# A change to a kernel

A Trainium2 kernel in raw Bass. Each change is traced through the code before it is run; then its result is given, and at the end why.

## The inputs

From the reference program:

~~~python
D_MODEL = 1024
BATCH = 1
SEQ = 256
DEPTH = 2
D_FF = 2816
DN_HEADS = 4
DN_HEAD_DIM = 128
DN_KEY_DIM = DN_HEADS * DN_HEAD_DIM
DN_VAL_DIM = DN_HEADS * DN_HEAD_DIM
DN_CONV = 4
DN_CHUNK = 64
CV_CHANNELS = 512
CV_KERNEL = 31
MLA_HEADS = 4
MLA_Q_LORA = 384
MLA_KV_LORA = 256
MLA_NOPE = 128
MLA_ROPE = 64
MLA_V = 128
ATTN_BLOCK = 128
ROPE_THETA = 10000.0
N_BRANCHES = 3
DEEPNORM_ALPHA = (2 * DEPTH) ** 0.25
DEEPNORM_BETA = (8 * DEPTH) ** -0.25
NORM_EPS = 1e-5
IN_SIZES = (DN_KEY_DIM, DN_KEY_DIM, DN_VAL_DIM, DN_VAL_DIM, DN_HEADS, DN_HEADS,
            2 * CV_CHANNELS, MLA_Q_LORA, MLA_KV_LORA, MLA_ROPE, N_BRANCHES * D_MODEL)
D_IN = sum(IN_SIZES)
N_MIXERS = 2
CONV_WIDTH = 3
ATTN_GROUPS = ((128, 1), (512, 4), (2048, 16))
N_GROUPS = len(ATTN_GROUPS)
HEADS_PER_GROUP = 5
HEAD_DIM = 64
ATTN_WIDTH = N_GROUPS * HEADS_PER_GROUP * HEAD_DIM
N_EXPERTS = 8
TOP_K = 2
D_FF_EXPERT = 2816
RMS_EPS = 1e-6
N_EVEN = (DEPTH + 1) // 2
N_ODD = DEPTH // 2
def setup_inputs(seed=0):
    out = dict(first_inputs(seed))
    for name, value in second_inputs(seed + 1).items():
        if name != "x":
            out[name + "_2"] = value
    return out
def setup_inputs(seed=0):
    import zlib
    import numpy as np
    out = dict(_drawn_inputs(seed))
    spreads = {}
    factors = {'b_gate': 8.0,
     'dn_a_log': 2.888,
     'dn_norm_w': 18.223,
     'cv_glu_b': 7.794,
     'cv_dw_b': 6.033,
     'cv_ln_g': 8.0,
     'cv_ln_b': 8.0,
     'cv_b_pw2': 4.579,
     'mla_q_norm_w': 8.0,
     'mla_kv_norm_w': 8.0}
    for name, (base, spread) in spreads.items():
        noise = np.random.default_rng([zlib.crc32(name.encode()), seed]).standard_normal(out[name].shape)
        drawn = base * np.exp(spread * noise) if base else spread * noise
        out[name] = jnp.asarray(drawn.astype(out[name].dtype))
    for name, factor in factors.items():
        out[name] = (out[name] * factor).astype(out[name].dtype)
    return out
~~~

## The kernel

This version passes the check below. Parts that the changes do not touch are left out, as marked.

~~~python
from contextlib import ExitStack
import numpy as np
import concourse.bass as bass
from concourse import mybir
F32 = mybir.dt.float32
F32R = mybir.dt.float32r
I32 = mybir.dt.int32
ALU = mybir.AluOpType
ACT = mybir.ActivationFunctionType
AX = mybir.AxisListType
P = 128
SEQ, D, DEPTH = 256, 1024, 2
TT = SEQ // P
KD = D // P
FF, FSTEP = 2816, 256
NS = FF // FSTEP
FB = FSTEP // P
# ... lines 18 to 22 left out
QB, KVB = QL // P, KVL // P
ALPHA = (2 * DEPTH) ** 0.25
LN_EPS, RMS_EPS, L2_EPS = 1e-5, 1e-6, 1e-6
# ... lines 26 to 31 left out
AH, AD, AG, AJ = 15, 64, 3, 5
AW = AH * AD
# ... lines 34 to 41 left out
LN_LAYER = 3
ROW_GATE, ROW_CONV, ROW_GLU, ROW_DWB, ROW_LNG, ROW_LNB, ROW_PW, ROW_QN, ROW_KVN, ROWS = (
# ... lines 44 to 71 left out
E_WIDTH, E_STEPS = 512, 6
# ... lines 73 to 98 left out
def build(nc, a, out):
    with ExitStack() as ctx:
        def sb(name, shape, dt=F32):
            return ctx.enter_context(nc.sbuf_tensor(name, shape, dt))
        def sem(name):
            return ctx.enter_context(nc.semaphore(name))
        def v3(tile, at, *dims):
            n = int(np.prod(dims))
            piece = tile[:, at:at + n]
            if len(dims) == 1:
                return piece
            names = "abcd"[:len(dims)]
            return piece.rearrange(f"p ({' '.join(names)}) -> p {' '.join(names)}", **dict(zip(names, dims)))
# ... lines 112 to 119 left out
        H = sb("H", [P, TT, D])
        HT = sb("HT", [P, KD, SEQ])
        ffn_tmp = sb("ffn_tmp", [P, 2 * FB * SEQ])
        row_g = sb("row_g", [P, D])
        row_b = sb("row_b", [P, D])
# ... lines 125 to 145 left out
        moments = sb("moments", [P, TT, 2])
        spread = sb("spread", [P, TT, 2])
        small = sb("small", [P, 328])
        arena_at = nc.sbuf_base
        arena = sb("arena", [P, 21552])
# ... lines 151 to 154 left out
        banks = ctx.enter_context(nc.psum_tensor("banks", [P, 8, 512], F32))
        acc = banks[:, 0:4, :].rearrange("p (t n) c -> p t (n c)", t=TT)
# ... lines 157 to 160 left out
        gate_parts, up_parts, down_parts = parts(6144, 2048, KD, FSTEP), parts(10240, 2048, KD, FSTEP), parts(14336, 2048, FB, D)
        x_parts, unit_parts = parts(2048, 2048, KD, SEQ), parts(0, 512, FB, SEQ)
        last_down_parts, last_unit_parts = parts(6144, 2048, FB, D), parts(10240, 512, FB, SEQ)
# ... lines 164 to 227 left out
        x_norm = v3(arena, 0, TT, D)
# ... lines 229 to 231 left out
        conv_o = v3(arena, 8224, KD, SEQ)
# ... lines 233 to 240 left out
        a_oT = v3(arena, 9728, KD, SEQ)
# ... lines 242 to 257 left out
        gate_row = row_g
# ... lines 259 to 282 left out
        gate_done, up_done, down_done = sem("gate_done"), sem("up_done"), sem("down_done")
        gate_high, up_high, down_high = sem("gate_high"), sem("up_high"), sem("down_high")
        gate_low, up_low, down_low = sem("gate_low"), sem("up_low"), sem("down_low")
        x_high, x_low = sem("x_high"), sem("x_low")
        unit_ready, unit_high = sem("unit_ready"), sem("unit_high")
        silu_done, act_ready, mod_used = sem("silu_done"), sem("act_ready"), sem("mod_used")
        mod_summed, mod_col_done = sem("mod_summed"), sem("mod_col_done")
        panel_in = [sem("panel0_in"), sem("panel1_in")]
        panel_used = sem("panel_used")
        norm_in, param_in = sem("norm_in"), sem("param_in")
        var_ready, std_ready, norm_done = sem("var_ready"), sem("std_ready"), sem("norm_done")
        turned, ht_ready = sem("turned"), sem("ht_ready")
# ... lines 295 to 313 left out
        y_done, y_merged = sem("y_done"), sem("y_merged")
        lora_var, lora_std, lora_norm, lora_turned, lora_ready = (
            sem("lora_var"), sem("lora_std"), sem("lora_norm"), sem("lora_turned"), sem("lora_ready"))
        up_pair, up_taken, qv_done, v_taken, q_rotated = sem("up_pair"), sem("up_taken"), sem("qv_done"), sem("v_taken"), sem("q_rotated")
# ... lines 318 to 324 stand in the diff
        a_pT_done, a_pT_ready, a_o_done, a_o_ready = sem("a_pT_done"), sem("a_pT_ready"), sem("a_o_done"), sem("a_o_ready")
        a_oT_done, a_oT_ready = sem("a_oT_done"), sem("a_oT_ready")
# ... lines 327 to 334 left out
        def expert_done(i, name, before=False):
# ... lines 336 to 338 left out
        def _(sp):
# ... lines 340 to 343 left out
            def gate_load(gate, n, s):
                sp.wait_ge(gate_low, n + s + 1)
                sp.dma_start(gate_w[:], gate[:, :, columns(s % NS if isinstance(s, int) else s)]).then_inc(gate_in, 16)
            def up_load(up, n, s):
                sp.wait_ge(up_low, n + s + 1)
                sp.dma_start(up_w[:], up[:, :, columns(s % NS if isinstance(s, int) else s)]).then_inc(up_in, 16)
            def down_load(down, n, s):
                sp.wait_ge(down_low, n + s + 1)
# ... lines 352 to 380 left out
            def panel_load(pieces, use, parity, l=None):
                sp.wait_ge(panel_used, use + 1)
                at = 0
                for name, r0, nr, c0, cols in pieces:
                    k = -(-nr // P)
                    src = a[name][bass.ds(l, 1), r0:r0 + nr, c0:c0 + cols] if l is not None else a[name][0:1, r0:r0 + nr, c0:c0 + cols]
                    if nr % P:
                        dst = panel[parity][0:nr, at:at + cols]
                        src = src.rearrange("o p n -> p (o n)")
                    else:
                        dst = v3(panel[parity], at, k, cols)
                        src = src.rearrange("o (k p) n -> p (o k) n", p=P)
                    sp.dma_start(dst, src).then_inc(panel_in[parity], 16)
                    at += k * cols
            def norm_loads(which, l):
                sp.dma_start(row_g[:], row(a[which + "_g"][bass.ds(l, 1), :])).then_inc(norm_in, 16)
                sp.dma_start(row_b[:], row(a[which + "_b"][bass.ds(l, 1), :])).then_inc(norm_in, 16)
# ... lines 398 to 423 left out
            with sp.Fori(0, DEPTH) as l:
                n = l * FFN_LAYER
                mod = a["mod_w_2"][bass.ds(l, 1)]
# ... lines 427 to 447 left out
            def expert_fetch(i, name, sources):
# ... lines 449 to 452 left out
                src = source[:, c.start // P:c.stop // P, :] if name[0] == "d" else source[:, :, c]
                sp.dma_start(expert_tile(name), src).then_inc(expert_in[E_SLOT[name]], 16)
            first = expert(0)
# ... lines 456 to 469 left out
            for t in range(TT):
                sp.wait_ge(out_ready, t + 1)
                sp.dma_start(out[0, t * P:(t + 1) * P, :], H[:, t, :]).then_inc(stored, 16)
# ... lines 473 to 530 left out
        mm = nc.tensor.matmul
# ... lines 532 to 534 left out
        def split_mm(out, w, x, start, stop):
            mm(out, w[0], x[0], start=start, stop=False)
            mm(out, w[0], x[1], start=False, stop=False)
            return mm(out, w[1], x[0], start=False, stop=stop)
        def ffn_in(bank, weights):
            for f in range(FB):
                for k in range(KD):
                    last = split_mm(banks[:, bank, f * SEQ:(f + 1) * SEQ], [w[:, k, f * P:(f + 1) * P] for w in weights],
                                    [v[:, k, :] for v in x_parts], k == 0, k == KD - 1)
            return last
        def ffn_gate(pe, n, s, ffn_in=ffn_in):
            pe.wait_ge(gate_low, n + s + 2)
            pe.wait_ge(silu_done, n + s + 1)
            ffn_in(4, gate_parts).then_inc(gate_done, 1)
        def ffn_up(pe, n, s, ffn_in=ffn_in):
# ... lines 550 to 564 stand in the diff
            ffn_gate(pe, n, 0)
            ffn_up(pe, n, 0)
# ... lines 567 to 577 stand in the diff
                for t in range(TT):
                    last = mm(banks[:, 6 + b // 4, (b % 4) * P:(b % 4 + 1) * P], x_norm[:, t, b * P:(b + 1) * P], pick[:, t, :],
                              start=t == 0, stop=t == TT - 1)
            last.then_inc(gathered, 1)
        def expert_in_pe(pe, i, name, bank, before=False):
# ... lines 583 to 594 left out
        def expert_turn_pe(pe, s, step):
# ... lines 596 to 598 left out
            last.then_inc(turned, 1)
        def expert_down_pe(pe, i, s, step):
            pe.wait_ge(expert_lo, E_BASE + expert_done(i, f"d{s}"))
            pe.wait_ge(act_ready, step + 1)
            w = expert_parts(f"d{s}")
            blocks = expert_cols(s) // P
            for c in range(2):
# ... lines 606 to 608 left out
                if s == E_STEPS - 1 and c == 0:
                    last.then_inc(down_done, 1)
            last.then_inc(expert_used, 1)
        def expert_pe(pe, i, final=False):
# ... lines 613 to 649 left out
        def turn_h(pe, done):
            for t in range(TT):
                pe.wait_ge(norm_done, done + t + 1)
                for half in range(2):
# ... lines 654 to 656 left out
                    last.then_inc(turned, 1)
        act_fn = nc.scalar.activation
        def panel_high(act, n, s, landed_, done, tile, weights, high):
            act.wait_ge(landed_, (n + s) * 16 + 16)
            act.wait_ge(done, n + s + 1)
            for half in halves(tile):
                act_fn(weights[0][:, half, :], tile[:, half, :], ACT.Copy).then_inc(high, 1)
        def halves(tile):
            k = tile.shape[1] // 2
            return slice(0, k), slice(k, 2 * k)
# ... lines 667 to 675 left out
        def turned_act(act, before):
            for t in range(TT):
                act.wait_ge(turned, before + 2 * t + 2)
                act_fn(x_parts[0][:, :, t * P:(t + 1) * P], turned_tile(t), ACT.Copy).then_inc(x_high, 1)
        def x_high_act(act, x=x_parts, width=SEQ):
            act.drain()
            for half in halves(HT):
                act_fn(x[0][:, half, :], HT[:, half, 0:width], ACT.Copy).then_inc(x_high, 1)
        def silu_act(act, n, s, width):
            act.wait_ge(gate_done, n + s + 2)
            act.wait_ge(unit_ready, n + s + 1)
            act_fn(ffn_tmp[:, 0:width], banks[:, 4, 0:width], ACT.Silu).then_inc(silu_done, 1)
        def ffn_act(act, n):
            def step(s, final=False):
# ... lines 690 to 697 left out
                act_fn((last_unit_parts if final else unit_parts)[0], act_t, ACT.Copy).then_inc(unit_high, 1)
# ... lines 699 to 702 left out
        def expert_high_act(act, i, name):
# ... lines 704 to 707 left out
            tile, high = expert_tile(name), expert_high(name)
            for half in halves(tile):
                act_fn(high[:, half, :], tile[:, half, :], ACT.Copy).then_inc(expert_hi, 1)
        def expert_silu_act(act, i, s, step, width):
            act.wait_ge(expert_used, E_BASE + expert_done(i, f"g{s}"))
            act.wait_ge(unit_ready, step + 1)
            act_fn(ffn_tmp[:, 0:width], banks[:, 4, 0:width], ACT.Silu).then_inc(silu_done, 1)
        def expert_unit_act(act, s, step):
            blocks = expert_cols(s) // P
            act.wait_ge(turned, E_TURNED + step + 1 - E_AT)
            act_fn(slot_unit_parts[0][:, 0:blocks, :], banks[:, 3, 0:blocks * P].rearrange("p (f c) -> p f c", f=blocks),
                   ACT.Copy).then_inc(unit_high, 1)
        def expert_act(act, i, weigh_act, gathered_act, slots_act, last=False):
# ... lines 721 to 730 left out
            final = E_STEPS - 1
# ... lines 732 to 737 left out
            expert_unit_act(act, final, at + final)
            if not last:
                expert_high_act(act, i, "u0")
            slots_act(i)
            if not last:
# ... lines 743 to 750 stand in the diff
                act.wait_ge(turned, before + i + 1)
                act_fn(HT[:, 4 * half:4 * half + 4, t * P:(t + 1) * P],
                       banks[:, (6, 4)[t] + half, :].rearrange("p (b c) -> p b c", b=4), ACT.Copy).then_inc(ht_ready, 1)
        tt, ts, stt = nc.vector.tensor_tensor, nc.vector.tensor_scalar, nc.vector.scalar_tensor_tensor
# ... lines 755 to 765 left out
        def panel_low(dve, n, s, high, tile, weights, low):
            for i, half in enumerate(halves(tile)):
                dve.wait_ge(high, (n + s) * 2 + i + 1)
# ... lines 769 to 776 left out
        def x_low_vec(dve, f, x=x_parts, width=SEQ):
            for i, half in enumerate(halves(HT)):
                dve.wait_ge(x_high, f * 2 + i + 1)
                tt(x[1][:, half, :], HT[:, half, 0:width], x[0][:, half, :].bitcast(F32), ALU.subtract).then_inc(x_low, 1)
        def turned_vec(dve, f):
            for t in range(TT):
                c = slice(t * P, (t + 1) * P)
                dve.wait_ge(x_high, f * 2 + t + 1)
                tt(x_parts[1][:, :, c], turned_tile(t), x_parts[0][:, :, c].bitcast(F32), ALU.subtract).then_inc(x_low, 1)
        def unit_vec(dve, n, s, width):
            dve.wait_ge(silu_done, n + s + 2)
            dve.wait_ge(up_done, n + s + 2)
            tt(v3(ffn_tmp, FB * SEQ, width), ffn_tmp[:, 0:width], banks[:, 5, 0:width], ALU.mult).then_inc(unit_ready, 1)
        def ffn_vec(dve, n, m=None):
            def step(s, final=False):
                if not final:
                    gate_vec(dve, n, s + 1)
                if m is not None and not final:
                    mod_vec(dve, m, s + 1, bass.ds(s * MOD_COLS + MOD_COLS, MOD_COLS))
                elif m is not None:
# ... lines 797 to 806 stand in the diff
                dve.wait_ge(unit_high, n + s + 1)
                tt(units[1], act_t, units[0].bitcast(F32), ALU.subtract).then_inc(act_ready, 1)
            up_vec(dve, n, 0)
            if m is not None:
                mod_vec(dve, m, 0, slice(0, MOD_COLS))
            with dve.Fori(0, NS - 1) as s:
                step(s)
            step(NS - 1, True)
        def expert_low_vec(dve, i, name):
            tile, rest, high = expert_tile(name), expert_tile(name, True), expert_high(name)
# ... lines 817 to 820 left out
        def expert_unit_vec(dve, i, s, step, width):
            dve.wait_ge(silu_done, step + 2)
            dve.wait_ge(expert_used, E_BASE + expert_done(i, f"u{s}"))
            tt(ffn_tmp[:, E_WIDTH:E_WIDTH + width], ffn_tmp[:, 0:width], banks[:, 5, 0:width], ALU.mult).then_inc(unit_ready, 1)
        def expert_rest_vec(dve, s, step):
            blocks = expert_cols(s) // P
            dve.wait_ge(unit_high, step + 1)
            tt(slot_unit_parts[1][:, 0:blocks, :], banks[:, 3, 0:blocks * P].rearrange("p (f c) -> p f c", f=blocks),
               slot_unit_parts[0][:, 0:blocks, :].bitcast(F32), ALU.subtract).then_inc(act_ready, 1)
        def expert_vec(dve, i, last=False):
# ... lines 831 to 839 left out
            final = E_STEPS - 1
            expert_rest_vec(dve, final - 1, at + final - 1)
            expert_low_vec(dve, i, f"d{final}")
            expert_unit_vec(dve, i, final, at + final, expert_cols(final))
# ... lines 844 to 846 left out
            expert_rest_vec(dve, final, at + final)
            if not last:
# ... lines 849 to 876 stand in the diff
                return panel[use % 2]
# ... lines 878 to 881 left out
            def project(tile, c, bank, half):
                for k in range(KD):
                    last = mm(bank[:, half * SEQ:(half + 1) * SEQ], tile[:, k, c:c + P], HT[:, k, :], start=k == 0, stop=k == KD - 1)
                return last
            def projection(use, first_pair):
                tile = v3(panel_ready(use), 0, KD, PANEL)
                for j in range(2):
# ... lines 889 to 892 left out
                    if j == 1:
                        pe.drain().then_inc(panel_used, 1)
# ... lines 895 to 914 left out
            pe.drain().then_inc(panel_used, 1)
# ... lines 916 to 919 left out
            pe.drain().then_inc(panel_used, 1)
# ... lines 921 to 926 left out
            pe.drain().then_inc(panel_used, 1)
# ... lines 928 to 1031 left out
            for c in range(4):
# ... lines 1033 to 1042 left out
                src = v_new if c else u_tok
# ... lines 1044 to 1057 left out
            pe.drain().then_inc(panel_used, 1)
# ... lines 1059 to 1067 left out
            pe.drain().then_inc(panel_used, 1)
# ... lines 1069 to 1090 left out
            for j in range(4):
                pe.wait_ge(y_merged, l * 12 + 4 + j + 1)
                src, w, kb = (cqT, uq_h, QB) if j < 2 else (ckvT, ukv_h, KVB)
# ... lines 1094 to 1099 left out
            pe.drain().then_inc(panel_used, 1)
# ... lines 1101 to 1120 left out
            for h in range(HEADS):
                for i in range(3):
                    src = first_s[:, h, :] if i == 0 else second_s[:, h, (i - 1) * P:i * P]
# ... lines 1124 to 1132 left out
            tile = v3(panel_ready(17), 0, HEADS, D)
            pe.wait_ge(mo_ready, l + 1)
            for j in range(4):
                out_pairs(tile, moT, HEADS, j, 2, mo_ready, l + 1)
# ... lines 1137 to 1151 stand in the diff
            def flat(ap):
                return ap.rearrange("p a b -> p (a b)")
            def gate_pair(i):
                act.wait_ge(pair_done, l * 22 + i)
                for half in range(2):
                    b = 2 * (i - 11) + half
                    last = act_fn(gates[:, b, :], banks[:, 4 + i % 4, half * SEQ:(half + 1) * SEQ], ACT.Sigmoid,
                                  bias=pcol[:, ROW_GATE + b:ROW_GATE + b + 1])
# ... lines 1160 to 1167 left out
            for i in range(6, 10):
                act.wait_ge(pair_done, l * 22 + i + 1)
                for half in range(2):
                    b = 2 * (i - 6) + half
                    dst = glu_a[:, b, :] if b < CB else glu_s[:, b - CB, :]
                    last = act_fn(dst, banks[:, 4 + i % 4, half * SEQ:(half + 1) * SEQ], ACT.Identity if b < CB else ACT.Sigmoid,
                                  bias=pcol[:, ROW_GLU + b:ROW_GLU + b + 1])
# ... lines 1175 to 1198 left out
            act_fn(soft_n, soft_n, ACT.Ln, bias=1.0).then_inc(gate_log, 1)
            act.wait_ge(tok_var, l + 1)
            act_fn(tok_sum, tok_sum, ACT.Sqrt, bias=L2_EPS).then_inc(tok_std, 1)
# ... lines 1202 to 1253 left out
            for b in range(CB):
                last = act_fn(cvT[:, b, :], banks[:, 6 + b // 2, (b % 2) * SEQ:(b % 2 + 1) * SEQ], ACT.Silu,
                              scale=pcol[:, ROW_LNG + b:ROW_LNG + b + 1], bias=pcol[:, ROW_LNB + b:ROW_LNB + b + 1])
# ... lines 1257 to 1299 left out
        def mixer_vec(dve, l):
# ... lines 1301 to 1320 left out
            for j in range(TAPS):
                dve.drain()
                for b in range(CB):
                    w = dwcol[:, CB * j + b:CB * j + b + 1]
                    src = glu_pad[:, b, 2 + j:2 + j + SEQ]
# ... lines 1326 to 1436 left out
            for c in range(4):
# ... lines 1438 to 1457 left out
                last.then_inc(y_merged, 1)
# ... lines 1459 to 1471 left out
            def merge(j, first_y, first_gate):
# ... lines 1473 to 1476 left out
                tt(m, m, branch, ALU.add).then_inc(y_merged, 1)
# ... lines 1478 to 1501 left out
            for j in range(2):
                src = banks[:, 4 + 3 * j, 0:SEQ].rearrange("p (h c) -> p h c", h=2)
                tt(first_s[:, j::2, :], src, mask, ALU.add)
                src = banks[:, 5 + j, :].rearrange("p (h c) -> p h c", h=2)
# ... lines 1506 to 1513 left out
            nc.vector.reciprocal(s_sum, s_sum)
            dve.drain()
            tt(first_s, first_s, wide(s_sum[:, 0:4], HEADS, P), ALU.mult)
# ... lines 1517 to 1523 stand in the diff
        PAIRS, TAKEN = DEPTH * 22, DEPTH * 23
        @block.tensor
        def _(pe):
            for s in (gate_done, up_done, down_done):
                pe.drain().then_inc(s, 1)
            pe.drain().then_inc(panel_used, 2)
# ... lines 1530 to 1537 left out
            with pe.Fori(0, DEPTH) as l:
# ... lines 1539 to 1543 left out
                mixer_pe(pe, l)
                turn_h(pe, l * 6 + 4)
# ... lines 1546 to 1558 stand in the diff
                last.then_inc(grow_done, 1)
                pe.wait_ge(ht_ready, 4 * (DEPTH + 1 + j))
                pe.wait_ge(grow_ready, j + 1)
            def panel_ready(use):
                pe.wait_ge(panel_in[use % 2], landed_second(use))
                return panel[use % 2]
            norm_pe(0)
            for use in range(6):
                tile = v3(panel_ready(use), 0, KD, PANEL)
                for j in range(2):
# ... lines 1569 to 1571 left out
                    for half in range(2):
                        c = (2 * j + half) * P
                        for k in range(KD):
                            last = mm(banks[:, 4 + i % 4, half * SEQ:(half + 1) * SEQ], tile[:, k, c:c + P], HT[:, k, :],
                                      start=k == 0, stop=k == KD - 1)
                    last.then_inc(pair_done, 1)
                pe.drain().then_inc(panel_used, 1)
# ... lines 1579 to 1591 stand in the diff
            for i in range(12):
                use, t = 8 + i // 2, i % 2
                cols = min(PANEL, 2 * AW - PANEL * (i // 2)) if i < 8 else AW // 2
                tile = v3(panel_ready(use), 0, KD, cols)
                if i >= 4:
                    pe.wait_ge(pair_taken, TAKEN + 8 + i - 3)
                for k in range(KD):
                    last = mm(banks[:, 4 + i % 4, 0:cols], HT[:, k, t * P:(t + 1) * P], tile[:, k, :], start=k == 0, stop=k == KD - 1)
                last.then_inc(pair_done, 1)
                if t == 1:
                    pe.drain().then_inc(panel_used, 1)
# ... lines 1603 to 1638 left out
            for q in range(4):
                for half in range(2):
                    b = 2 * q + half
                    n = min(P, AW - b * P)
                    for t in range(TT):
# ... lines 1644 to 1659 stand in the diff
                    last = mm(banks[:, 6, t * NE:(t + 1) * NE], HT[:, k, t * P:(t + 1) * P], router[:, k, :], start=k == 0, stop=k == KD - 1)
            last.then_inc(route_done, 1)
# ... lines 1662 to 1679 left out
        def _(act):
# ... lines 1681 to 1685 left out
            act_fn(small[:, 320:324], banks[:, 0, 160:164], ACT.Copy).then_inc(col_ready, 1)
# ... lines 1687 to 1689 left out
            with act.Fori(0, DEPTH) as l:
# ... lines 1691 to 1694 left out
                std_act(act, l * LN_LAYER + 1, 4 * LN_EPS)
                ht_act(act, l * 12 + 4)
                mixer_act(act, l)
                std_act(act, l * LN_LAYER + 2, LN_EPS)
                gate_act(act, n + NS, 0)
                turned_act(act, l * 12 + 8)
# ... lines 1701 to 1712 stand in the diff
                    for half in range(2):
                        b = 2 * q + half
# ... lines 1715 to 1720 stand in the diff
                last.then_inc(grow_ready, 1)
            norm_act(0)
            for i in range(8):
# ... lines 1724 to 1732 stand in the diff
                act.wait_ge(pair_done, PAIRS + 12 + i + 1)
                use, t = i // 2, i % 2
                cols = min(PANEL, 2 * AW - PANEL * use) if i < 8 else AW // 2
                dst = a_qk[:, t, use * PANEL:use * PANEL + cols] if i < 8 else a_v[:, t, (use - 4) * cols:(use - 3) * cols]
                act_fn(dst, banks[:, 4 + i % 4, 0:cols], ACT.Copy).then_inc(pair_taken, 1)
# ... lines 1738 to 1753 left out
            for q in range(4):
                act.wait_ge(a_oT_done, q + 1)
                blocks_act(a_oT, 4 + q, q).then_inc(a_oT_ready, 1)
# ... lines 1757 to 1759 left out
            def gathered_act(i):
                act.wait_ge(gathered, i + 1)
                for b in range(KD):
                    last = act_fn(HT[:, b, 0:P], banks[:, 6 + b // 4, (b % 4) * P:(b % 4 + 1) * P], ACT.Identity,
                                  scale=mod_scale[:, b:b + 1], bias=mod_col[:, 72 + b:73 + b])
                last.then_inc(x_ready, 1)
                x_high_act(act, slot_x_parts, P)
            def slots_act(i):
                act.wait_ge(down_done, i + FFNS * NS + 2)
                act_fn(slot_out[:, 0:512], banks[:, 0, :], ACT.Copy)
                act.wait_ge(expert_used, E_BASE + expert_done(i, "d5"))
                act_fn(slot_out[:, 512:D], banks[:, 1, :], ACT.Copy).then_inc(slots_taken, 1)
            def weigh_act(i):
                act.wait_ge(weigh_turned, i + 1)
                act_fn(weighT.rearrange("p t c -> p (t c)"), banks[:, 2, 0:SEQ], ACT.Copy).then_inc(weigh_taken, 1)
# ... lines 1775 to 1786 left out
        def _(dve):
# ... lines 1788 to 1790 left out
            dve.drain().then_inc(norm_done, TT)
# ... lines 1792 to 1827 left out
            with dve.Fori(0, DEPTH) as l:
                n = l * FFN_LAYER
# ... lines 1830 to 1864 stand in the diff
            for i in range(4):
                two = slice(2 * i, 2 * i + 2)
                dve.wait_ge(pair_done, PAIRS + 8 + i + 1)
                tt(v_pad[:, two, 4:260], banks[:, 4 + i, :].rearrange("p (a b) -> p a b", a=2), c_conv[:, two, :], ALU.mult)
                for j in range(3):
                    dve.drain()
                    for b in (2 * i, 2 * i + 1):
                        w = misc_col[:, 8 + 8 * j + b:9 + 8 * j + b]
                        if j == 0:
                            ts(conv_o[:, b, :], v_pad[:, b, 2:2 + SEQ], w, None, ALU.mult)
                        else:
                            stt(conv_o[:, b, :], v_pad[:, b, 2 + j:2 + j + SEQ], w, conv_o[:, b, :], ALU.mult, ALU.add)
# ... lines 1877 to 1890 stand in the diff
                src = a_qk[:, t, :].rearrange("p (h c) -> p h c", c=AD)
# ... lines 1892 to 1895 left out
                x1, x2 = src[:, :, 0:HALF], src[:, :, HALF:]
# ... lines 1897 to 1937 left out
            for t in range(TT):
                for i, heads in enumerate((8, AH - 8)):
                    c = slice(8 * i * AD, (8 * i + heads) * AD)
# ... lines 1941 to 1948 stand in the diff
            nc.vector.memset(experts_sum, 0.0)
# ... lines 1950 to 1953 left out
            def first_largest(src, top, hot):
                nc.vector.tensor_reduce(top, src, AX.X, ALU.max)
# ... lines 1956 to 2052 left out
            with dve.Fori(0, last_item) as i:
# ... lines 2054 to 2057 left out
                dve.drain()
            expert_vec(dve, last_item, True)
# ... lines 2060 to 2071 stand in the diff
        'cv_w_pw2', 'cv_b_pw2', 'mla_q_norm_w', 'mla_w_uq', 'mla_kv_norm_w', 'mla_w_ukv', 'mla_w_o', 'w_out', 'ln2_g',
        'ln2_b', 'ffn2_w_gate', 'ffn2_w_up', 'ffn2_w_down', 'ln3_g', 'ln3_b', 'c_2', 'positions_2', 'mod_w_2',
# ... lines 2074 to 2090 left out
~~~

## The check

Each version is built for the chip and then run in the instruction-level simulator with its race detector on. The run must end, and the outputs must be finite and agree with the reference within bounds. A version can fail by a data race, a semaphore race, a deadlock, NaN or inf, wrong values, a read of memory that it has not written, or a refusal by the build. The simulator fills memory that was never written with NaN and refuses most reads of bytes that still belong to an earlier tile. The race detector takes semaphore waits and drains, with what follows from them, as order. Queue order serves between TensorE's matmuls and transposes, except in the row-tile case below; on another engine it does not order a compute instruction's write after an earlier compute instruction's read, whatever the distance. It also counts as data races, when nothing orders them, two engines on one PSUM bank and 32-partition quadrant, reads included; two matmuls from different row tiles of one tiling mode into one bank and quadrant; and two Pool instructions in which different Q7 cores both read or both write the same 16 partitions, the cores being counted from each operand's start partition. A wait on an engine's compute instruction covers its earlier compute instructions. Most reads of SBUF or PSUM bytes last written under another tensor's name are refused, padding included.

## Change 1, to the kernel above

~~~diff
--- before.py
+++ after.py
@@ -318,7 +318,7 @@
         rot_turned, rot_ready = sem("rot_turned"), sem("rot_ready")
         score_done, max_ready, exp_ready, prob_ready = sem("score_done"), sem("max_ready"), sem("exp_ready"), sem("prob_ready")
         probT_done, probT_ready, mo_done, mo_ready = sem("probT_done"), sem("probT_ready"), sem("mo_done"), sem("mo_ready")
-        mix_done = sem("mix_done")
+        mix_done, tile_done = sem("mix_done"), sem("tile_done")
         diag_ready, grow_done, grow_ready, conv_ready = sem("diag_ready"), sem("grow_done"), sem("grow_ready"), sem("conv_ready")
         a_rotated, a_turned, a_qk_ready = sem("a_rotated"), sem("a_turned"), sem("a_qk_ready")
         a_scored, a_masked, a_max, a_exp = sem("a_scored"), sem("a_masked"), sem("a_max"), sem("a_exp")
@@ -550,15 +550,29 @@
             pe.wait_ge(up_low, n + s + 2)
             pe.wait_ge(unit_ready, n + s + 1)
             ffn_in(5, up_parts).then_inc(up_done, 1)
+        def down_block(units, weights, f, t, start, stop):
+            for c in range(2):
+                last = split_mm(banks[:, 2 * t + c, :], [u[:, f, t * P:(t + 1) * P] for u in units],
+                                [w[:, f, c * 512:(c + 1) * 512] for w in weights], start, stop)
+            return last
+        def ffn_down_last(pe, n):
+            for t in range(TT):
+                for s, units, weights in ((NS - 2, unit_parts, down_parts), (NS - 1, last_unit_parts, last_down_parts)):
+                    if t == 0:
+                        pe.wait_ge(down_low, n + s + 2)
+                        pe.wait_ge(act_ready, n + s + 1)
+                    for f in range(FB):
+                        last = down_block(units, weights, f, t, False, s == NS - 1 and f == FB - 1)
+                    if t == TT - 1:
+                        last.then_inc(down_done, 1)
+                    elif s == NS - 1:
+                        last.then_inc(tile_done, 1)
         def ffn_down(pe, n, s, first=False, final=False, units=unit_parts, weights=down_parts, width=SEQ):
             pe.wait_ge(down_low, n + s + 2)
             pe.wait_ge(act_ready, n + s + 1)
             for f in range(FB):
                 for t in range(width // P):
-                    for c in range(2):
-                        last = split_mm(banks[:, 2 * t + c, :], [u[:, f, t * P:(t + 1) * P] for u in units],
-                                        [w[:, f, c * 512:(c + 1) * 512] for w in weights],
-                                        first and f == 0, final and f == FB - 1)
+                    last = down_block(units, weights, f, t, first and f == 0, final and f == FB - 1)
             last.then_inc(down_done, 1)
         def ffn_pe(pe, n, f):
             pe.wait_ge(x_low, f * 2 + 2)
@@ -567,11 +581,13 @@
             ffn_gate(pe, n, 1)
             ffn_up(pe, n, 1)
             ffn_down(pe, n, 0, first=True)
-            with pe.Fori(2, NS) as s:
+            with pe.Fori(2, NS - 1) as s:
                 ffn_gate(pe, n, s)
                 ffn_up(pe, n, s)
                 ffn_down(pe, n, s - 1)
-            ffn_down(pe, n, NS - 1, final=True, units=last_unit_parts, weights=last_down_parts)
+            ffn_gate(pe, n, NS - 1)
+            ffn_up(pe, n, NS - 1)
+            ffn_down_last(pe, n)
         def gather_pe(pe, i):
             pe.wait_ge(pick_ready, i + 1)
             for b in range(KD):
@@ -743,8 +759,9 @@
                 expert_high_act(act, i + 1, "g1")
                 expert_silu_act(act, i, 0, at + E_STEPS, E_WIDTH)
         def std_act(act, m, eps):
-            act.wait_ge(var_ready, m)
-            act_fn(spread[:, :, 0], moments[:, :, 1], ACT.Sqrt, bias=eps).then_inc(std_ready, 1)
+            for t in range(TT):
+                act.wait_ge(var_ready, m * TT - TT + t + 1)
+                act_fn(spread[:, t, 0:1], moments[:, t, 1:2], ACT.Sqrt, bias=eps).then_inc(std_ready, 1)
         def ht_act(act, before):
             for i in range(4):
                 t, half = i // 2, i % 2
@@ -797,10 +814,10 @@
                     mod_vec(dve, m, NS, slice(NS * MOD_COLS, 3 * D))
                     dve.drain().then_inc(mod_summed, 1)
                 dve.drain()
-                unit_vec(dve, n, s, FB * SEQ)
                 if final:
                     panel_low(dve, n, s, down_high, down_w, last_down_parts, down_low)
-                else:
+                unit_vec(dve, n, s, FB * SEQ)
+                if not final:
                     up_vec(dve, n, s + 1)
                     down_vec(dve, n, s)
                 units = last_unit_parts if final else unit_parts
@@ -849,28 +866,28 @@
                 expert_low_vec(dve, i, "u0")
                 expert_low_vec(dve, i + 1, "g1")
                 expert_unit_vec(dve, i, 0, at + E_STEPS, E_WIDTH)
-        def layer_norm(dve, m, scale, mod=None):
-            for t in range(TT):
+        def layer_norm(dve, m, scale, whole, mod=None):
+            for t in range(TT):
+                if t == 0:
+                    dve.wait_ge(tile_done, m)
+                else:
+                    dve.wait_ge(*whole)
                 stt(H[:, t, :], H[:, t, :], scale, acc[:, t, :], ALU.mult, ALU.add)
-            dve.drain()
-            for t in range(TT):
+                dve.drain()
                 for half in range(2):
                     nc.vector.bn_stats(stats[:, t, half, :], H[:, t, half * 512:(half + 1) * 512])
-            dve.drain()
-            for t in range(TT):
+                dve.drain()
                 nc.vector.bn_aggr(moments[:, t, :], stats[:, t, :, :])
-            dve.drain().then_inc(var_ready, 1)
-            dve.wait_ge(norm_in, m * 32)
-            for t in range(TT):
+                dve.drain().then_inc(var_ready, 1)
+                dve.wait_ge(norm_in, m * 32)
                 stt(H[:, t, :], H[:, t, :], moments[:, t, 0:1], row_g[:], ALU.subtract, ALU.mult)
-            dve.wait_ge(std_ready, m)
-            nc.vector.reciprocal(spread[:, :, 1], spread[:, :, 0])
-            dve.drain()
-            for t in range(TT):
-                stt(H[:, t, :], H[:, t, :], spread[:, t, 1:2], row_b[:], ALU.mult, ALU.add).then_inc(norm_done, 1)
-                if t == 0 and mod is not None:
+                dve.wait_ge(std_ready, m * TT - TT + t + 1)
+                nc.vector.reciprocal(spread[:, t, 1:2], spread[:, t, 0:1])
+                dve.drain()
+                if t == 1 and mod is not None:
                     dve.wait_ge(mod_col_done, mod + 1)
                     tt(mod_col[:, bass.ds(mod * 24, 24)], banks[:, 4, 0:24], mod_bias[:, bass.ds(mod * 24, 24)], ALU.add)
+                stt(H[:, t, :], H[:, t, :], spread[:, t, 1:2], row_b[:], ALU.mult, ALU.add).then_inc(norm_done, 1)
         def mixer_pe(pe, l):
             def panel_ready(use):
                 pe.wait_ge(panel_in[use % 2], l * LANDED_LAYER[use % 2] + landed(use))
@@ -1137,15 +1154,17 @@
             pe.drain().then_inc(panel_used, 1)
             for i in range(2):
                 tile = v3(panel_ready(18 + i), 0, 4, D)
-                for k in range(4):
-                    if k % 2 == 0:
-                        pe.wait_ge(y_merged, l * 12 + 8 + (4 * i + k) // 2 + 1)
-                    for t in range(TT):
+                for t in range(TT):
+                    for k in range(4):
+                        if t == 0 and k % 2 == 0:
+                            pe.wait_ge(y_merged, l * 12 + 8 + (4 * i + k) // 2 + 1)
                         for c in range(2):
                             last = mm(banks[:, 2 * t + c, :], merged[:, 4 * i + k, t * P:(t + 1) * P], tile[:, k, c * 512:(c + 1) * 512],
                                       start=i == 0 and k == 0, stop=i == 1 and k == 3)
-                pe.drain().then_inc(panel_used, 1)
+                    if i == 1 and t == 0:
+                        last.then_inc(tile_done, 1)
             pe.drain().then_inc(mix_done, 1)
+            pe.drain().then_inc(panel_used, 2)
         def mixer_act(act, l):
             def copy(out, src):
                 return act_fn(out, src, ACT.Copy)
@@ -1517,7 +1536,6 @@
             tt(second_s, second_s, wide(s_sum[:, 4:8], HEADS, SEQ), ALU.mult).then_inc(prob_ready, 1)
             for j in range(4):
                 merge(j, 8, 2 * KD)
-            dve.wait_ge(mix_done, l + 1)
         NORMS = DEPTH * LN_LAYER
         FFN2 = DEPTH * FFN_LAYER
         FFNS = 2 * DEPTH + 1
@@ -1546,13 +1564,14 @@
                 ffn_pe(pe, n + NS, l * 2 + 1)
                 mod_pe(pe, l * 2 + 1)
             def norm_pe(j):
-                pe.wait_ge(norm_done, 2 * (NORMS + 2 + j))
-                for q in range(4):
-                    for half in range(2):
-                        b = 2 * q + half
-                        for t in range(TT):
+                for t in range(TT):
+                    pe.wait_ge(norm_done, 2 * (NORMS + 1 + j) + t + 1)
+                    for q in range(4):
+                        for half in range(2):
+                            b = 2 * q + half
                             last = turn(banks[:, 4 + q, half * SEQ + t * P:half * SEQ + (t + 1) * P], x_norm[:, t, b * P:(b + 1) * P])
-                    last.then_inc(turned, 1)
+                        if t == TT - 1:
+                            last.then_inc(turned, 1)
                 pe.wait_ge(diag_ready, j + 1)
                 for i in range(2):
                     last = mm(banks[:, i, :], ones[:], diag[:, 4 * i:4 * i + 4, :].rearrange("p b c -> p (b c)"), start=True, stop=True)
@@ -1579,13 +1598,15 @@
             pe.wait_ge(conv_ready, 1)
             for i in range(2):
                 tile = v3(panel_ready(6 + i), 0, 4, D)
-                for k in range(4):
-                    for t in range(TT):
+                for t in range(TT):
+                    for k in range(4):
                         for c in range(2):
-                            mm(banks[:, 2 * t + c, :], conv_o[:, 4 * i + k, t * P:(t + 1) * P], tile[:, k, c * 512:(c + 1) * 512],
-                               start=i == 0 and k == 0, stop=i == 1 and k == 3)
-                pe.drain().then_inc(panel_used, 1)
+                            last = mm(banks[:, 2 * t + c, :], conv_o[:, 4 * i + k, t * P:(t + 1) * P], tile[:, k, c * 512:(c + 1) * 512],
+                                      start=i == 0 and k == 0, stop=i == 1 and k == 3)
+                    if i == 1 and t == 0:
+                        last.then_inc(tile_done, 1)
             pe.drain().then_inc(mix_done, 1)
+            pe.drain().then_inc(panel_used, 2)
             norm_pe(1)
             ffn_pe(pe, FFN2, FFNS - 1)
             norm_pe(2)
@@ -1644,16 +1665,17 @@
                         last = turn(banks[0:n, 4 + q, half * SEQ + t * P:half * SEQ + (t + 1) * P], a_o[:, t, b * P:b * P + n])
                 last.then_inc(a_oT_done, 1)
             pe.wait_ge(a_oT_ready, 4)
-            for i in range(2):
-                tile = v3(panel_ready(14 + i), 0, 4, D)
-                for k in range(4):
-                    n = min(P, AW - (4 * i + k) * P)
-                    for t in range(TT):
-                        for c in range(2):
-                            mm(banks[:, 2 * t + c, :], a_oT[0:n, 4 * i + k, t * P:(t + 1) * P], tile[0:n, k, c * 512:(c + 1) * 512],
-                               start=i == 0 and k == 0, stop=i == 1 and k == 3)
-                pe.drain().then_inc(panel_used, 1)
+            tiles = [v3(panel_ready(14 + i), 0, 4, D) for i in range(2)]
+            for t in range(TT):
+                for k in range(KD):
+                    n = min(P, AW - k * P)
+                    for c in range(2):
+                        last = mm(banks[:, 2 * t + c, :], a_oT[0:n, k, t * P:(t + 1) * P], tiles[k // 4][0:n, k % 4, c * 512:(c + 1) * 512],
+                                  start=k == 0, stop=k == KD - 1)
+                if t == 0:
+                    last.then_inc(tile_done, 1)
             pe.drain().then_inc(mix_done, 1)
+            pe.drain().then_inc(panel_used, 2)
             norm_pe(3)
             for t in range(TT):
                 for k in range(KD):
@@ -1701,12 +1723,12 @@
                 ffn_act(act, n + NS)
                 std_act(act, l * LN_LAYER + 3, 4 * LN_EPS)
             def rms_act(j):
-                act.wait_ge(var_ready, NORMS + 1 + j)
                 for t in range(TT):
-                    act_fn(x_norm[:, t, :], H[:, t, :], ACT.Square, accum_out=moments[:, t, 1:2])
-                act.drain()
-                act_fn(spread[:, :, 0], moments[:, :, 1], ACT.Sqrt, scale=1.0 / D, bias=RMS_EPS).then_inc(std_ready, 1)
-            def norm_act(j):
+                    act.wait_ge(var_ready, (NORMS + j) * TT + t + 1)
+                    act_fn(x_norm[:, TT - 1, :], H[:, t, :], ACT.Square, accum_out=moments[:, t, 1:2])
+                    act.drain()
+                    act_fn(spread[:, t, 0:1], moments[:, t, 1:2], ACT.Sqrt, scale=1.0 / D, bias=RMS_EPS).then_inc(std_ready, 1)
+            def norm_act(j, high=False):
                 rms_act(j)
                 for q in range(4):
                     act.wait_ge(turned, 4 * (NORMS + j) + q + 1)
@@ -1715,6 +1737,10 @@
                         last = act_fn(HT[:, b, :], banks[:, 4 + q, half * SEQ:(half + 1) * SEQ], ACT.Identity,
                                       scale=mod_scale[:, b:b + 1], bias=mod_col[:, 24 * j + b:24 * j + b + 1])
                     last.then_inc(ht_ready, 1)
+                    if high and q % 2:
+                        half = halves(HT)[q // 2]
+                        act.drain()
+                        act_fn(x_parts[0][:, half, :], HT[:, half, :], ACT.Copy).then_inc(x_high, 1)
                 act.wait_ge(grow_done, j + 1)
                 for i in range(2):
                     last = act_fn(gate_row[:, i * 512:(i + 1) * 512], banks[:, i, :], ACT.Copy)
@@ -1724,9 +1750,9 @@
                 act.wait_ge(pair_done, PAIRS + i + 1)
                 dst = b_conv if i < 4 else c_conv
                 act_fn(dst[:, 2 * (i % 4):2 * (i % 4) + 2, :], banks[:, 4 + i % 4, :].rearrange("p (a b) -> p a b", a=2), ACT.Copy).then_inc(pair_taken, 1)
-            norm_act(1)
+            act.wait_ge(mix_done, DEPTH + 1)
             gate_act(act, FFN2, 0)
-            x_high_act(act)
+            norm_act(1, True)
             ffn_act(act, FFN2)
             norm_act(2)
             for i in range(12):
@@ -1830,35 +1856,39 @@
                 gate_vec(dve, n, 0)
                 turned_vec(dve, l * 2)
                 ffn_vec(dve, n, l * 2)
-                dve.wait_ge(down_done, n + NS + 1)
-                layer_norm(dve, l * LN_LAYER + 1, 2 * ALPHA, l * 2)
+                layer_norm(dve, l * LN_LAYER + 1, 2 * ALPHA, (down_done, n + NS + 1), l * 2)
                 mixer_vec(dve, l)
-                layer_norm(dve, l * LN_LAYER + 2, ALPHA)
+                layer_norm(dve, l * LN_LAYER + 2, ALPHA, (mix_done, l + 1))
                 gate_vec(dve, n + NS, 0)
                 turned_vec(dve, l * 2 + 1)
                 ffn_vec(dve, n + NS, l * 2 + 1)
-                dve.wait_ge(down_done, n + 2 * NS + 1)
-                layer_norm(dve, l * LN_LAYER + 3, 2 * ALPHA, l * 2 + 1)
-            def norm_vec(j):
-                m = NORMS + 1 + j
-                dve.drain()
+                layer_norm(dve, l * LN_LAYER + 3, 2 * ALPHA, (down_done, n + 2 * NS + 1), l * 2 + 1)
+            def norm_start(j):
                 stt(mod_scale, mod_col[:, 24 * j + 8:24 * j + 16], 1.0, mod_bias[:, 96 + 8 * j:104 + 8 * j], ALU.add, ALU.mult)
-                dve.drain().then_inc(var_ready, 1)
                 for b in range(KD):
                     last = ts(diag[:, b, :], ident[:], mod_col[:, 24 * j + 16 + b:24 * j + 17 + b], None, ALU.mult)
                 last.then_inc(diag_ready, 1)
-                dve.wait_ge(std_ready, m)
-                nc.vector.reciprocal(spread[:, :, 1], spread[:, :, 0])
-                dve.drain()
+            def norm_vec(j):
                 for t in range(TT):
+                    dve.wait_ge(std_ready, (NORMS + j) * TT + t + 1)
+                    nc.vector.reciprocal(spread[:, t, 1:2], spread[:, t, 0:1])
+                    dve.drain()
                     ts(x_norm[:, t, :], H[:, t, :], spread[:, t, 1:2], None, ALU.mult).then_inc(norm_done, 1)
-            def residual(j, src):
+            def residual(j, src, tile=None, whole=None):
                 dve.wait_ge(grow_ready, j + 1)
+                if j + 1 < 4:
+                    norm_start(j + 1)
                 for t in range(TT):
-                    tt(x_norm[:, t, :], src[:, t, :], gate_row[:], ALU.mult)
-                dve.drain()
-                for t in range(TT):
-                    tt(H[:, t, :], H[:, t, :], x_norm[:, t, :], ALU.add)
+                    if t == 0 and tile is not None:
+                        dve.wait_ge(tile_done, tile)
+                    if t == 1 and whole is not None:
+                        dve.wait_ge(*whole)
+                    tt(ffn_tmp[:], src[:, t, :], gate_row[:], ALU.mult)
+                    dve.drain()
+                    tt(H[:, t, :], H[:, t, :], ffn_tmp[:], ALU.add)
+                    dve.drain().then_inc(var_ready, 1)
+            dve.drain().then_inc(var_ready, TT)
+            norm_start(0)
             norm_vec(0)
             nc.vector.memset(v_pad[:, :, 0:4], 0.0)
             dve.wait_ge(pair_taken, TAKEN + 8)
@@ -1877,14 +1907,12 @@
                 dve.drain()
                 last = tt(conv_o[:, two, :], conv_o[:, two, :], b_conv[:, two, :], ALU.mult)
             last.then_inc(conv_ready, 1)
-            dve.wait_ge(mix_done, DEPTH + 1)
-            residual(0, acc)
+            residual(0, acc, NORMS + 1, (mix_done, DEPTH + 1))
             norm_vec(1)
             gate_vec(dve, FFN2, 0)
             x_low_vec(dve, FFNS - 1)
             ffn_vec(dve, FFN2)
-            dve.wait_ge(down_done, FFN2 + NS + 1)
-            residual(1, acc)
+            residual(1, acc, NORMS + 2, (down_done, FFN2 + NS + 1))
             norm_vec(2)
             dve.wait_ge(pair_taken, TAKEN + 8 + 8)
             for t in range(TT):
@@ -1941,8 +1969,7 @@
                     last = tt(a_o[:, t, c].rearrange("p (h c) -> p h c", c=AD), banks[:, 2 * t + i, 0:heads * AD].rearrange("p (h c) -> p h c", c=AD),
                               wide(a_coef[:, t * AH + 8 * i:t * AH + 8 * i + heads], heads, AD), ALU.mult)
             last.then_inc(a_o_ready, 1)
-            dve.wait_ge(mix_done, DEPTH + 2)
-            residual(2, acc)
+            residual(2, acc, NORMS + 3, (mix_done, DEPTH + 2))
             norm_vec(3)
             for e in range(NE):
                 nc.vector.memset(r_rank[:, e:e + 1], float(NE - e))
@@ -2060,12 +2087,11 @@
             sum_vec(last_item)
             dve.drain()
             residual(3, experts_sum)
-            dve.drain().then_inc(var_ready, 1)
-            dve.wait_ge(std_ready, NORMS + 5)
-            nc.vector.reciprocal(spread[:, :, 1], spread[:, :, 0])
             dve.wait_ge(norm_in, NORMS * 32 + 16)
-            dve.drain()
-            for t in range(TT):
+            for t in range(TT):
+                dve.wait_ge(std_ready, (NORMS + 4) * TT + t + 1)
+                nc.vector.reciprocal(spread[:, t, 1:2], spread[:, t, 0:1])
+                dve.drain()
                 stt(H[:, t, :], H[:, t, :], spread[:, t, 1:2], row_b[:], ALU.mult, ALU.mult).then_inc(out_ready, 1)
 _INS = ['x', 'positions', 'ln1_g', 'ln1_b', 'ffn1_w_gate', 'ffn1_w_up', 'ffn1_w_down', 'w_in', 'b_gate', 'dn_conv_w',
         'dn_a_log', 'dn_dt_bias', 'dn_norm_w', 'dn_w_o', 'cv_glu_b', 'cv_dw_w', 'cv_dw_b', 'cv_ln_g', 'cv_ln_b',
~~~

### Trace

1. The diff, in order:
- New semaphore `tile_done`.
- `down_block` factored out. `ffn_down_last` runs FFN steps NS-2 and NS-1 tile by tile on banks 2t, 2t+1, with `tile_done` and `down_done`; the PE loop ends at NS-1.
- `std_act` per tile: `var_ready`, `std_ready`, `spread`, `moments`.
- Final DVE step: `panel_low` before `unit_vec`.
- `layer_norm` per tile, waiting on `tile_done` and then `whole`; the mod add moves to t=1.
- Mixer output loop becomes i, t, k; `panel_used` rises by 2 after `mix_done`. The DVE wait on `mix_done` leaves `mixer_vec`.
- `norm_pe` per tile; conv and attention output loops reordered.
- `rms_act` per tile, scratch `x_norm[:, 1]`; `norm_act(1, True)` makes the x high parts; `gate_act(FFN2)` moves earlier.
- `norm_start` split out and called inside `residual`; `residual` uses `ffn_tmp`. Final norm per tile.

2. Does `tile_done` count right? Per layer: FFN 1, mixer 1, FFN 1. `layer_norm` waits for m = 3l+1, 3l+2, 3l+3, hence 1 to 6. Conv makes 7 = NORMS+1, FFN2 makes 8, attention makes 9, the three values in the `residual` calls. Each wait has one producer, on PE.

3. Is `down_done` still complete? It starts at 1. With NS=11: step 0 gives one, the loop s=2..9 gives downs 1..8, and the last pair at t=1 gives two. That is 11, so `n + NS + 1` is reached once, at the end of bank 3. Starts: only step 0 with f=0 sets start; each bank then receives steps 1..8, 9, 10 in the old order. Stop falls at NS-1, f=1 for both tiles.

4. Can `ffn_down_last` hang? At t=0 PE runs step 9, then waits `down_low` n+12 and `act_ready` n+11 before `down_done` shows step 9 complete. A producer of the final parts that waited for `down_done` n+11 would close a cycle. The final parts lie at 6144 and 10240, over the gate and up parts, not over `down_parts` or `unit_parts`, so they need not wait for step 9. DVE's `panel_low` waits only for `down_high`. ACT's final lines 690 to 697 are left out; nothing printed closes a cycle.

5. `panel_low` now precedes `unit_vec` in the final step. Its low part writes 8192..10239, last read by gate step 10. It follows `down_high`, for which ACT has overwritten 6144..8191, read by the same matmuls; ACT's own order against `gate_done` is in those left-out lines. `down_w` arrives after `down_low` n+11, made in the DVE step before. Whether ACT asks for `unit_ready` before making `down_high` is not printed; the unit copy is the tail of its step.

6. PSUM during overlap. `acc[:, 0]` is banks 0 and 1, `acc[:, 1]` banks 2 and 3. After `tile_done` PE writes only banks 2 and 3 of acc while DVE reads 0 and 1. The increment sits on the last t=0 matmul, and the Trainium skill's TensorE page states that matmuls complete in program order, so bank 0 is finished too. For t=1 DVE waits for `whole`.

7. `layer_norm` by hand, m=1. t=0: H write, drain, `bn_stats`, drain, `bn_aggr`, drain with `var_ready` 1, H write, wait `std_ready` 1, reciprocal, drain, final H write. t=1 uses 2 and 2. ACT waits `m*2-2+t+1` = 1, 2. For m=6: 11, 12. The bn reads of H are drained before H is rewritten. The mod add reads bank 4 before the t=1 write that raises `norm_done`; `turn_h` touches bank 4 only for t=1, so it follows that read.

8. Second-stage counts. `var_ready` 12, then +2 = 14; `rms_act(0)` waits 13, 14. `residual(0)` makes 15, 16 for `rms_act(1)`; `residual(3)` makes 21, 22 for the final waits. `std_ready` follows the same numbers. `norm_done` is 2+12 = 14; `norm_pe(0)` waits 15, 16; j=3 waits 21, 22.

9. Does the Square scratch hit live bytes? `rms_act(2)` at t=0 runs while PE still reads `unit_parts`, arena 0..1023, and `last_unit_parts`, 10240..11263. The scratch is arena 1024..2047, outside both. At t=1 it is rewritten after an ACT drain. DVE writes `x_norm[:, 0]` only after both residual tiles, past `down_done`. Conv input 8224..10271 and attention input 9728..11775 are also clear.

10. `ffn_tmp` in `residual`: 2*2*256 = 1024 = D columns, shapes agree. Write, drain, read, drain, so t=1 may overwrite. The last ACT read gave `unit_high`, on which DVE waited. The next silu comes after `rms_act` saw the drained `var_ready`. For experts, PE's turn leads through `turned` and `unit_high` to DVE.

11. `norm_start(j+1)` writes `mod_scale` and `diag` after `grow_ready` j+1. That increment follows ACT's uses of `mod_scale`, and through `grow_done` PE's read of `diag`. PE's next grow into banks 0 and 1 needs `norm_done` of norm j+1, after the acc reads. j+1 stops at 3, so the experts keep theirs. `norm_start(0)` is covered for ACT through `norm_done` and `turned`. But `diag` is now written before `mix_done` or `down_done`. Its placement is left out; an overlay on live arena bytes or `ffn_tmp` cannot be shown.

12. Mixer, conv and attention loops. Mixer: t=0, i=0 waits for merges at k=0 and k=2, so t=1 finds all four. Each bank starts at its first k and stops at the last. Attention k=7 has n = 960-896 = 64 and uses `tiles[1][0:64, 3]`, the old operands. Use 15 needs only releases through use 13, given by the earlier loop. Two releases after the final drain restore the total.

13. `gate_act(FFN2)` writes 6144..8191 after `mix_done` 7 for parity with `DEPTH+1` = 3: the 7 belongs to `tile_done`; `mix_done` is 2 after the layers and 3 here, so the wait is exact. DVE's conv reads precede `conv_ready`, hence `mix_done`. In `norm_act(1, True)` q=1 completes HT blocks 0..3, drains, copies half 0; q=3 does half 1. Two `x_high` increments, as `x_low_vec` expects.

14. `norm_pe` tile order: t=0 fills the first 128 columns of each half in banks 4..7, t=1 the rest, and bank 4+q raises `turned` at t=1. ACT reads bank 4 while PE is already on bank 5. The final norm waits 21 and 22, drains, then scales H; ACT's Square of that tile is complete by then.

15. Weighing: no fault follows from the printed lines. The riskiest new access is the early t=0 work beside PE's t=1 matmuls. It is closed by the `tile_done` increment on bank 1's last matmul and by the scratch at 1024..2047. The remaining doubt is ACT's left-out final step and the place of `diag`; the forecast is a pass.

Verdict before the run: it passes the check (chance of passing: 76 in 100).

### Result

The version passed the check.

## Why change 1 passed

A near version failed with a data race:

~~~text
RaceCondition: Single-core race (core 0)
WRITE(arena) without proper synchronization with prior op READ(ffn_arena_49) which is PE instruction #8868, but this WRITE is only synchronized with PE instructions through #8863.
Prior Instruction I-4281 :  PE Matmult out=[dt.float32@banks_set+1536:[[4096, 128], [1, 512]]] in=[dt.float32r@ffn_arena_49_set+16896:[[21552, 128], [1, 512]], dt.float32r@ffn_arena_49_set+128:[[21552, 128], [1, 128]]] start_tensor_calc=False stop_tensor_calc=False tile_size=(128, 128) tile_position=(0, 0) 
[cut]
~~~

From that version to this one:

~~~diff
--- before.py
+++ after.py
@@ -1726,5 +1726,5 @@
                 for t in range(TT):
                     act.wait_ge(var_ready, (NORMS + j) * TT + t + 1)
-                    act_fn(x_norm[:, t, :], H[:, t, :], ACT.Square, accum_out=moments[:, t, 1:2])
+                    act_fn(x_norm[:, TT - 1, :], H[:, t, :], ACT.Square, accum_out=moments[:, t, 1:2])
                     act.drain()
                     act_fn(spread[:, t, 0:1], moments[:, t, 1:2], ACT.Sqrt, scale=1.0 / D, bias=RMS_EPS).then_inc(std_ready, 1)
@@ -1884,7 +1884,7 @@
                     if t == 1 and whole is not None:
                         dve.wait_ge(*whole)
-                    tt(x_norm[:, t, :], src[:, t, :], gate_row[:], ALU.mult)
+                    tt(ffn_tmp[:], src[:, t, :], gate_row[:], ALU.mult)
                     dve.drain()
-                    tt(H[:, t, :], H[:, t, :], x_norm[:, t, :], ALU.add)
+                    tt(H[:, t, :], H[:, t, :], ffn_tmp[:], ALU.add)
                     dve.drain().then_inc(var_ready, 1)
             dve.drain().then_inc(var_ready, TT)
~~~

The riskiest place is `residual(1, acc, NORMS + 2, (down_done, FFN2 + NS + 1))`. After `tile_done`, DVE and ACT start on tile 0 while PE still runs tile 1 of `ffn_down_last`, reading `unit_parts` at arena columns 0..1023.

The near version put the product in `x_norm[:, t, :]` and the Square scratch in the same place, which for t=0 is also columns 0..1023. Its message fits exactly. The matmul writes offset 1536, bank 3. It reads `ffn_arena_49` at 128, the high unit part with f=0, t=1, and at 16896, the low down part with c=1. That is the fifth matmul after the t=0 group, and 8863 + 5 = 8868. So #8863 is the matmul that raises `tile_done`. The writer's own line is cut. It is likely the DVE product, the first of the two writes; ACT's Square at t=0 has the same exposure.

Here `tt(ffn_tmp[:], src[:, t, :], gate_row[:], ALU.mult)` leaves the arena, and `x_norm[:, TT - 1, :]` covers 1024..2047, clear of both unit parts and of the down weights. `norm_vec` writes `x_norm[:, 0, :]` only after the wait on `whole`. The deciding rule, from the check and the message, is that a wait covers PE only up to the instruction that raised it.

On a chip. No chip run of this version is shown, and a pass in the simulator leaves that open.

The trace in hindsight. The forecast was right. Step 9 decided it: it placed the Square scratch at 1024..2047, outside the unit parts, and tied DVE's tile 0 write to `down_done`. Step 10 covered `ffn_tmp`. One wording is false: step 13 says `gate_act(FFN2)` runs "after `mix_done` 7"; the wait is `DEPTH + 1` = 3, as the same step then finds. Steps 4, 5 and 11 rested on left-out lines: ACT's final FFN step and the place of `diag`. The pass settles these doubts for the simulator: no hang in the final step, and no race or wrong value from the early `diag` write.

To carry over. When a consumer is released after the first tile of an accumulation, check every scratch buffer it writes, not only the banks it reads, against the operands that the remaining tiles' matmuls still read.
